# A change to a kernel

A Trainium2 kernel in raw Bass. Each change is traced through the code before it is run; then its result is given, and at the end why.

## The inputs

From the reference program:

~~~python
D_MODEL = 2048
BATCH = 1
SEQ = 256
DEPTH = 2
RET_HEADS = 4
RET_HEAD_DIM = D_MODEL // 8
RET_V_DIM = D_MODEL // 8
RET_W = RET_HEADS * RET_HEAD_DIM
RET_VW = RET_HEADS * RET_V_DIM
RET_CHUNK = 128
ROPE_BASE = 10000.0
LRU_W = D_MODEL // 2
LRU_BLOCKS = 8
LRU_BW = LRU_W // LRU_BLOCKS
LRU_CONV = 4
LRU_C = 8.0
MOBA_HEADS = 16
MOBA_HEAD_DIM = D_MODEL // MOBA_HEADS
MOBA_W = MOBA_HEADS * MOBA_HEAD_DIM
MOBA_BLOCK = 256
MOBA_TOPK = 3
MOBA_QCHUNK = 32
REL_BUCKETS = 32
REL_MAX_DIST = 128
D_FF = 11 * D_MODEL // 4
FFN_CONV = 3
EPS = 1e-6
EV_IN = 3 * RET_W + RET_VW + 2 * LRU_W
EV_CAT = RET_VW + LRU_W
OD_IN = 3 * MOBA_W
kernel_name = "hybrid_retention_rglru_moba_convffn"
_drawn_inputs = setup_inputs
def setup_inputs(seed: int = 0) -> dict:
    key = jax.random.key(seed)
    ks = jax.random.split(key, 24)
    ne = (DEPTH + 1) // 2
    no = DEPTH // 2
    f32 = jnp.float32
    def nrm(k, shape, fan):
        return jax.random.normal(k, shape, f32) * (fan ** -0.5)
    def gain(k, shape):
        return 1.0 + 0.02 * jax.random.normal(k, shape, f32)
    def small(k, shape):
        return 0.01 * jax.random.normal(k, shape, f32)
    u = jax.random.uniform(ks[11], (ne, LRU_W), f32, minval=0.9, maxval=0.999)
    p = u ** (1.0 / LRU_C)
    lam = jnp.log(p) - jnp.log1p(-p)
    return {
        "x": jax.random.normal(ks[0], (BATCH, SEQ, D_MODEL), f32),
        "norm_mix": gain(ks[1], (DEPTH, D_MODEL)),
        "norm_ffn": gain(ks[2], (DEPTH, D_MODEL)),
        "ev_w_in": nrm(ks[3], (ne, D_MODEL, EV_IN), D_MODEL),
        "ret_norm": gain(ks[4], (ne, RET_VW)),
        "lru_conv_w": nrm(ks[5], (ne, LRU_CONV, LRU_W), LRU_CONV),
        "lru_conv_b": small(ks[6], (ne, LRU_W)),
        "lru_w_a": nrm(ks[7], (ne, LRU_BLOCKS, LRU_BW, LRU_BW), LRU_BW),
        "lru_b_a": small(ks[8], (ne, LRU_W)),
        "lru_w_i": nrm(ks[9], (ne, LRU_BLOCKS, LRU_BW, LRU_BW), LRU_BW),
        "lru_b_i": small(ks[10], (ne, LRU_W)),
        "lru_lambda": lam,
        "ev_w_out": nrm(ks[12], (ne, EV_CAT, D_MODEL), EV_CAT),
        "od_w_in": nrm(ks[13], (no, D_MODEL, OD_IN), D_MODEL),
        "q_norm": gain(ks[14], (no, MOBA_HEAD_DIM)),
        "k_norm": gain(ks[15], (no, MOBA_HEAD_DIM)),
        "od_w_out": nrm(ks[16], (no, MOBA_W, D_MODEL), MOBA_W),
        "rel_bias": 0.1 * jax.random.normal(ks[17], (REL_BUCKETS, MOBA_HEADS), f32),
        "ffn_w_up": nrm(ks[18], (DEPTH, D_MODEL, 2 * D_FF), D_MODEL),
        "ffn_conv_w": nrm(ks[19], (DEPTH, FFN_CONV, 2 * D_FF), FFN_CONV),
        "ffn_conv_b": small(ks[20], (DEPTH, 2 * D_FF)),
        "ffn_w_down": nrm(ks[21], (DEPTH, D_FF, D_MODEL), D_FF),
    }
def setup_inputs(seed=0):
    import zlib
    import numpy as np
    out = dict(_drawn_inputs(seed))
    spreads = {}
    factors = {'norm_ffn': 2.71,
     'ret_norm': 6.013,
     'lru_conv_b': 2.689,
     'lru_b_a': 64.0,
     'lru_b_i': 54.247,
     'q_norm': 8.0,
     'k_norm': 8.0,
     'rel_bias': 26.333,
     'ffn_conv_b': 5.542}
    for name, (base, spread) in spreads.items():
        noise = np.random.default_rng([zlib.crc32(name.encode()), seed]).standard_normal(out[name].shape)
        drawn = base * np.exp(spread * noise) if base else spread * noise
        out[name] = __import__('jax').numpy.asarray(drawn.astype(out[name].dtype))
    for name, factor in factors.items():
        out[name] = (out[name] * factor).astype(out[name].dtype)
    return out
~~~

## The kernel

This version passes the check below. Parts that the changes do not touch are left out, as marked.

~~~python
import numpy as np
import concourse.bass as bass
from concourse import mybir
F32, F32R = mybir.dt.float32, mybir.dt.float32r
ALU, ACT, AX = mybir.AluOpType, mybir.ActivationFunctionType, mybir.AxisListType
P = 128
D = 2048
S = 256
KT = D // P
D_FF = 11 * D // 4
FT = D_FF // P
NB = 512
BT = NB // P
CT = 2
RING = 4
WARM = 14
LINE = 512
KC = KT // CT
# ... lines 19 to 24 stand in the diff
LRU_TAPS, FFN_TAPS = 4, 3
HEADS, HEAD_DIM = 16, 128
REL_BUCKETS, REL_MAX_DIST = 32, 128
MASKED = -1e30
LOG1P_TERMS = 10
PARAM_FIELDS = [("gain", 4 * KT), ("ret_norm", 8), ("lru_conv_w", LRU_TAPS * 8), ("lru_conv_b", 8),
                ("lru_b_a", 8), ("lru_b_i", 8), ("lru_lambda", 8), ("q_norm", 1), ("k_norm", 1),
# ... lines 32 to 43 left out
ODD_BANKS = [0, 6, 2] + [4, 6, 0] * 3
# ... lines 45 to 51 left out
class Phase:
    def __init__(self, layer):
        self.layer = layer
        self.n_in = layer * LAYER_BLOCKS
        self.n_out = self.n_in + INB
        self.n_up = self.n_out + OUTB
        self.n_down = self.n_up + 2 * PAIRS
        self.q_in = layer * LAYER_TURNS
        self.q_out = self.q_in + INB * KC // RING
# ... lines 61 to 70 stand in the diff
    def __init__(self, eng, sem):
        self.eng, self.sem, self.base, self.n = eng, sem, 0, 0
    def __call__(self, instruction):
        self.n += 1
        instruction.then_inc(self.sem, 1)
    def sync(self):
        self.eng.wait_ge(self.sem, self.base + self.n)
def spread(ap, n):
    return bass.AP(ap.tensor, ap.offset, [ap.ap[0], [0, n], ap.ap[1]])
def build(nc, x_t, params, w_gates, rope, decay, rel_bias, buckets, identity,
          w_in0, w_out0, w_up0, w_down0, w_in1, w_out1, w_up1, w_down1, out_t):
    w_in, w_out = (w_in0, w_in1), (w_out0, w_out1)
    w_up, w_down = (w_up0, w_up1), (w_down0, w_down1)
    phases = (Phase(0), Phase(1))
    at = [(nc.sbuf_base + LINE - 1) // LINE * LINE]
    def place(name, shape, dtype=F32, offset=None):
        size = int(np.prod(shape[1:])) * 4
        if offset is None:
            offset = at[0]
            at[0] += (size + 31) // 32 * 32
        return nc.alloc_sbuf_tensor_at(name, shape, dtype, offset=offset), offset
    raw, _ = place("raw", [P, RING, CT, NB])
    w_hi, _ = place("w_hi", [P, RING, CT, NB], F32R)
    w_lo, _ = place("w_lo", [P, RING, CT, NB], F32R)
    x_res, _ = place("x_res", [P, KT, S])
    xs, _ = place("xs", [P, KT, 2, S], F32R)
# ... lines 97 to 104 stand in the diff
    sumsq, _ = place("sumsq", [P, S])
    rstd, _ = place("rstd", [P, S + 2])
    par, _ = place("par", [P, N_PARAMS])
    lru_c, _ = place("lru_c", [P, 8])
    small, _ = place("small", [P, 4, 8])
    qk_small, _ = place("qk_small", [P, 4, 8])
    assert at[0] <= nc.sbuf_usable_end, (at[0], nc.sbuf_usable_end)
# ... lines 112 to 114 left out
    def work(name, shape, offset=None):
        if offset is None:
            offset = ws[0]
# ... lines 118 to 120 left out
    xc, _ = work("xc", [P, 8, S])
    gl_gelu, _ = work("gl_gelu", [P, 8, S])
    lru_t, lru_t_at = work("lru_t", [P, BT, S])
    lru_w, _ = work("lru_w", [P, BT, S])
    rope_t, _ = work("rope_t", [P, 2, S])
    decay_t, _ = work("decay_t", [P, RET_HEADS, S])
    rq, _ = work("rq", [P, BT, S])
    rk, _ = work("rk", [P, BT, S])
    rv, rv_at = work("rv", [P, 2, NB])
    ret_gate, _ = work("ret_gate", [P, BT, S])
    rot_a, _ = work("rot_a", [P, BT, S])
    rot_b, _ = work("rot_b", [P, BT, S])
    gates_w, _ = work("gates_w", [P, 2, 8, P], rv_at)
    ret_s, _ = work("ret_s", [P, 2, 3 * P], lru_t_at)
    ret_o, ret_sq = rot_b, rot_a
    ws[0] = act_at + 16 * 2 * S * 4
    bias, _ = work("bias", [P, HEADS, S])
    aq, _ = work("aq", [P, 2, BT, S])
    ak, _ = work("ak", [P, 2, BT, S])
    av, _ = work("av", [P, 2, 2, NB])
    probs, _ = work("probs", [P, BT, 3 * P])
    probs_t, _ = work("probs_t", [P, BT, 3 * P])
    att_sq, _ = work("att_sq", [P, BT, S])
    sq_hi, _ = place("sq_hi", [P, BT, S], F32R, buf_g_at)
    sq_lo, _ = place("sq_lo", [P, BT, S], F32R, buf_v_at)
    rel_ext, _ = place("rel_ext", [P, HEADS], F32, act_at)
    bucket_t, _ = place("bucket_t", [P, 3 * P], F32, act_at + 64)
    line, _ = place("line", [P, 3 * P], F32, act_at + 64 + 3 * P * 4)
    bias_line = nc.dram_tensor("bias_line", (HEADS, 3 * P), F32, kind="Internal").ap()
    ps = nc.alloc_psum_tensor("ps", [P, 8, NB], F32)
    def sem(name):
        return nc.alloc_semaphore(name)
    landed = [sem(f"landed{s}") for s in range(RING)]
    hi_ready, lo_ready, chunk_used = sem("hi_ready"), sem("lo_ready"), sem("chunk_used")
    cross_copied, acc_drained, normed = sem("cross_copied"), sem("acc_drained"), sem("normed")
    cross_half, half_drained = sem("cross_half"), sem("half_drained")
    first_loaded, gain_loaded = sem("first_loaded"), sem("gain_loaded")
# ... lines 158 to 168 stand in the diff
    line_done, line_copied, line_stored = sem("line_done"), sem("line_copied"), sem("line_stored")
    bias_loaded = sem("bias_loaded")
    xc_first, xc_ready = sem("xc_first"), sem("xc_ready")
    gelu_gl = sem("gelu_gl")
    gates_done, gates_read, lru_tanh, lru_sqrt = sem("gates_done"), sem("gates_read"), sem("lru_tanh"), sem("lru_sqrt")
    mix_prod, mix_hi, mix_lo = sem("mix_prod"), sem("mix_hi"), sem("mix_lo")
    rot_ready, gate_silu = sem("rot_ready"), sem("gate_silu")
    ret_scored, ret_s_ready, ret_out = sem("ret_scored"), sem("ret_s_ready"), sem("ret_out")
    ret_squared, ret_copied, ret_summed, ret_rsq, ret_stat_read = (
        sem("ret_squared"), sem("ret_copied"), sem("ret_summed"), sem("ret_rsq"), sem("ret_stat_read"))
    ret_sq_hi, ret_split = sem("ret_sq_hi"), sem("ret_split")
    ones_rounded = sem("ones_rounded")
    qk_squared, qk_rsq, qk_stat_read, qk_scaled, qk_turned, qk_ready = (
        sem("qk_squared"), sem("qk_rsq"), sem("qk_stat_read"), sem("qk_scaled"), sem("qk_turned"), sem("qk_ready"))
    scored, negmax_ready, exp_done, probs_ready = (
        sem("scored"), sem("negmax_ready"), sem("exp_done"), sem("probs_ready"))
    turned, turned_copied, pv_done = sem("turned"), sem("turned_copied"), sem("pv_done")
    x_turned, x_natural = sem("x_turned"), sem("x_natural")
# ... lines 187 to 192 stand in the diff
    def tiles(bank, n=4):
        return ps[:, bank:bank + (n + 1) // 2, :].rearrange("p b (u s) -> p (b u) s", s=S)[:, 0:n, :]
    qk_raw = [buf[:, :, :].rearrange("p (t u) s -> p t (u s)", t=2) for buf in (buf_g, buf_v)]
    qk_sum, qk_mean, qk_root, qk_tmp = (qk_small[:, k, :] for k in range(4))
    def chunk_end(q, c):
        return RING * q + c + 1
    MIX_ORDER = ([4, 5, 6, 7, 0, 1, 2, 3], list(range(KC)))
    block = nc.Block()
    block.__enter__()
    @block.sync
    def _(sp):
        def load(w, q, c, cols, rows):
            s = c % RING
            turn = q + c // RING
            if not (isinstance(turn, int) and turn == 0):
# ... lines 208 to 213 stand in the diff
                for c in range(KC):
                    if (l, b, c) == (0, 0, 0):
                        for u, landing in enumerate((tile_landed, landed[0])):
                            sp.dma_start(raw[:, 0, u, :], w_in[0][u * P:(u + 1) * P, col:col + NB]).then_inc(landing, 16)
                        continue
                    if (l, b, c) == (0, 0, 5):
                        sp.dma_start(par[:, 4 * KT:], params[:, 4 * KT:]).then_inc(const_loaded, 16)
                    load(w_in[l], ph.q_in + 2 * b, c, slice(col, col + NB), c)
                    if (l, b) == (0, 0) and c in (1, 3, 4):
                        j = (1, 3, 4).index(c) + 1
                        part = slice(j * BT, (j + 1) * BT)
                        sp.dma_start(x_res[:, part, :], x_t[:, part, :]).then_inc(x_loaded[j], 16)
# ... lines 226 to 239 stand in the diff
                for c in DOWN_TAIL:
                    load(w_down[l], ph.q_down, FC * b + c, cols, c)
        for t in range(2):
            sp.wait_ge(last_added, t + 1)
            sp.dma_start(out_t[:, t, (OUTB - 1) * NB:], x_nat[:, OUTB - 1, t, :]).then_inc(last_stored, 16)
        sp.wait_ge(last_stored, 16 * 2)
# ... lines 246 to 252 stand in the diff
        pool.wait_ge(chunk_used, KC - 1)
        pool.dma_start(gates_w[:, :, :, :], w_gates).then_inc(work_loaded, 16)
        pool.dma_start(rope_t[:, :, :], rope).then_inc(work_loaded, 16)
        pool.dma_start(decay_t[:, :, :], decay).then_inc(work_loaded, 16)
        pool.dma_start(ident[:, :], identity).then_inc(work_loaded, 16)
        pool.wait_ge(line_copied, 1)
        pool.dma_start(bias_line[:, :], line[0:HEADS, :]).then_inc(line_stored, 16)
        pool.wait_ge(line_stored, 16)
        pool.wait_ge(chunk_used, RING * LAYER_TURNS)
        hankel = bass.AP(bias_line.tensor, 0, [[1, P], [3 * P, HEADS], [1, S]])
        pool.dma_start(bias[:, :, :], hankel).then_inc(bias_loaded, 16)
        for b in range(OUTB - 1):
            pool.wait_ge(acc_drained, phases[1].n_down + b + 1)
            pool.dma_start(out_t[:, :, b * NB:(b + 1) * NB], x_nat[:, b, :, :]).then_inc(stored, 16)
        pool.wait_ge(stored, 16 * (OUTB - 1))
    @block.scalar
    def _(eng):
        act_f = nc.scalar.activation
        step = Steps(eng, act_step)
        eng.dma_start(par[:, 0:4 * KT], params[:, 0:4 * KT]).then_inc(gain_loaded, 16)
        eng.dma_start(x_res[:, 0:CT, :], x_t[:, 0:CT, :]).then_inc(first_loaded, 16)
        eng.dma_start(x_res[:, CT:BT, :], x_t[:, CT:BT, :]).then_inc(x_loaded[0], 16)
        eng.wait_ge(consts_set, 1)
        act_f(ones_r[:, :], ones[:, :], ACT.Copy).then_inc(ones_rounded, 1)
        def split(q, c):
            s, turn = c % RING, q + c // RING
            eng.wait_ge(landed[s], 16 * (turn + 1))
            if not (isinstance(turn, int) and turn == 0):
                eng.wait_ge(chunk_used, RING * (turn - 1) + s + 1)
            act_f(w_hi[:, s, :, :], raw[:, s, :, :], ACT.Copy).then_inc(hi_ready, 1)
        def copy_cross(n, used, group, halved=False):
            eng.wait_ge(chunk_used, used)
            if not (isinstance(n, int) and n == 0):
                eng.wait_ge(acc_drained, n)
            if halved:
                act_f(cross[:, 0:2, :], ps[:, 4 * group:4 * group + 2, S:2 * S], ACT.Copy).then_inc(cross_half, 1)
                act_f(cross[:, 2:4, :], ps[:, 4 * group + 2:4 * group + 4, S:2 * S], ACT.Copy).then_inc(cross_copied, 1)
            else:
# ... lines 291 to 297 stand in the diff
            eng.wait_ge(ss_added, 3 * norm + max(j - 1, 0))
            dst = buf_g if j else buf_v
            act_f(dst[:, :, :], x_res[:, j * BT:(j + 1) * BT, :], ACT.Square).then_inc(squared, 1)
        def split_x_pair(c):
            for t in range(CT * c, CT * (c + 1)):
                ins = act_f(xs[:, t, 0, :], x_res[:, t, :], ACT.Copy, scale=param("gain", t))
            ins.then_inc(first_hi, 1)
        def residual(stage, j, n, used, group, norm):
            if stage == 2:
                copy_cross(n, used, group)
            if stage == 3 and norm is not None:
                eng.wait_ge(acc_drained, n + 1)
                split_x(j, norm)
        def stats(norm):
# ... lines 312 to 335 stand in the diff
        def conv_b_at(layer, half, j, t):
            base = PARAM_AT["ffn_conv_b"] + layer * 2 * FT + half * FT + t
            return par[:, bass.ds(base + j * BT, 1)]
        def lru_conv_first(half):
            eng.wait_ge(normed, half + 1)
            for t in range(BT):
                k = half * BT + t
                ins = act_f(xc[:, k, :], h[:, t, :], ACT.Identity, scale=param("lru_conv_w", (LRU_TAPS - 1) * 8 + k),
                            bias=param("lru_conv_b", k))
# ... lines 345 to 361 left out
        def lru_root(half):
            eng.wait_ge(lru_tanh, half + 1)
            act_f(buf_g[:, :, :], lru_t[:, :, :], ACT.Sqrt, scale=-1.0).then_inc(lru_sqrt, 1)
        def mix_split(k, first_tile, src):
# ... lines 366 to 368 left out
            act_f(act[:, first_tile:first_tile + BT, 0, :], src, ACT.Copy).then_inc(mix_hi, 1)
        def gelu_branch(half):
            eng.wait_ge(normed, 3 + half)
            act_f(gl_gelu[:, half * BT:(half + 1) * BT, :], h[:, :, :], ACT.Gelu_apprx_tanh).then_inc(gelu_gl, 1)
        def silu_gate(grp):
            eng.wait_ge(normed, (7, 10)[grp])
            act_f(ret_gate[:, :, :], h[:, :, :], ACT.Silu).then_inc(gate_silu, 1)
        def ret_square(grp):
            eng.wait_ge(ret_out, grp + 1)
            act_f(ret_sq[:, :, :], tiles(RET_OUT_BANK[grp]), ACT.Square).then_inc(ret_squared, 1)
# ... lines 379 to 394 left out
        def qk_copy(i, is_k):
            eng.wait_ge(qk_turned, 2 * i + is_k + 1)
            act_f((ak if is_k else aq)[:, i % 2, :, :], tiles(ODD_BANKS[3 * i + is_k]), ACT.Copy,
                  scale=param("k_norm" if is_k else "q_norm")).then_inc(qk_ready, 1)
# ... lines 399 to 455 left out
        for ph in phases:
            l = ph.layer
            post = odd_post if l else even_post
            for b in range(INB):
                if (l, b) == (0, 1):
                    eng.wait_ge(const_loaded, 16)
                for c in range(KC):
                    if (l, b, c) == (0, 0, 0):
# ... lines 464 to 469 left out
                        act_f(w_hi[:, 0, 1, :], raw[:, 0, 1, :], ACT.Copy).then_inc(hi_ready, 1)
# ... lines 471 to 480 left out
                    if (l, b, c) == (0, 0, 5):
                        eng.wait_ge(line_done, 1)
                        act_f(line[0:HEADS, :], ps[0:HEADS, 5, 0:3 * P], ACT.Copy).then_inc(line_copied, 1)
                    if (l, b, c) == (0, 1, 4):
                        eng.wait_ge(lam_abs, 1)
                        act_f(small[:, 1, :], small[:, 0, :], ACT.Exp, scale=-1.0).then_inc(lam_exp, 1)
# ... lines 487 to 496 left out
            for c in range(KC):
                split(ph.q_up, c)
                residual(c, 3, ph.n_out + 3, RING * ph.q_up, 1, 2 * l + 1)
                if l and c in (5, 7):
                    for j in (c - 5, c - 4):
                        eng.wait_ge(x_turned, j + 1)
                        eng.wait_ge(xs_lo, 4 * (2 * l) + j + 1)
                        banks = ps[:, TURN_BANK[j]:TURN_BANK[j] + 2, :]
                        act_f(x_nat[:, j, :, :], banks, ACT.Copy).then_inc(x_natural, 1)
            for c in range(KC):
                split(ph.q_up + 2, c)
                if c == 0:
                    stats(2 * l + 1)
                mlp_post(c, ph, 0, 0)
# ... lines 511 to 527 stand in the diff
                for c in DOWN_TAIL:
                    split(ph.q_down, FC * b + c)
    @block.tensor
    def _(pe):
        mm = nc.tensor.matmul
        def chunk_products(q, c, src, kt, group, first, last, drained=None, tile_wait=None):
            s, turn = c % RING, q + c // RING
            if tile_wait is not None:
                pe.wait_ge(tile_wait, 1)
            else:
                pe.wait_ge(lo_ready, RING * turn + s + 1)
            for u in range(CT):
                if tile_wait is not None and u == 1:
                    pe.wait_ge(lo_ready, 1)
                rhs = src[:, bass.ds(kt + u, 1), :, :].rearrange("p t a s -> p (t a s)")
                def hi(m):
                    return mm(ps[:, 4 * group + m, :], w_hi[:, s, u, m * P:(m + 1) * P], rhs,
                              start=first and u == 0, stop=False)
                def lo(m):
                    return mm(ps[:, 4 * group + m, 0:S], w_lo[:, s, u, m * P:(m + 1) * P], rhs[:, 0:S],
                              start=False, stop=last and u == CT - 1)
                for m in range(0, BT, 2):
                    if drained is not None and (u, m) == (0, BT // 2):
                        pe.wait_ge(acc_drained, drained)
                    hi(m)
                    hi(m + 1)
                    lo(m)
                    ins = lo(m + 1)
            ins.then_inc(chunk_used, 1)
        def chunk_rows(q, c, kt, bank, first, last, tail):
            s, turn = c % RING, q + c // RING
            pe.wait_ge(lo_ready, RING * turn + s + 1)
            for t, u in ([(t, u) for t in range(2) for u in range(CT)] if tail else [(t, u) for u in range(CT) for t in range(2)]):
                x_hi, x_lo = (act[:, kt + u, a, t * P:(t + 1) * P] for a in range(2))
# ... lines 562 to 567 left out
            if not tail:
                ins.then_inc(chunk_used, 1)
        def turn_x(j):
            if j >= 2:
                pe.wait_ge(x_natural, 4 - j)
            banks = ps[:, TURN_BANK[j]:TURN_BANK[j] + 2, :]
# ... lines 574 to 577 left out
        def chunk_values(q, c, bank, first, last):
            s, turn = c % RING, q + c // RING
            pe.wait_ge(lo_ready, RING * turn + s + 1)
            for u in range(CT):
                for t in range(2):
                    x_hi, x_lo = (xs[:, CT * (c % KC) + u, a, t * P:(t + 1) * P] for a in range(2))
                    out = ps[:, bank + t, :]
                    mm(out, x_hi, w_hi[:, s, u, :], start=first and u == 0, stop=False)
                    mm(out, x_hi, w_lo[:, s, u, :], start=False, stop=False)
                    ins = mm(out, x_lo, w_hi[:, s, u, :], start=False, stop=last and u == CT - 1)
            ins.then_inc(chunk_used, 1)
# ... lines 589 to 648 left out
        def qk_turn(i, is_k):
            pe.wait_ge(qk_scaled, 2 * i + is_k + 1)
            to = tiles(ODD_BANKS[3 * i + is_k])
# ... lines 652 to 696 left out
        for _ in range(WARM):
            mm(ps[:, 7, 0:P], ones[:, :], ones[:, :], start=True, stop=True)
        for ph in phases:
# ... lines 700 to 702 left out
            for b in range(INB):
                for c in range(KC):
# ... lines 705 to 714 left out
                    if c == 0 and l == 0 and EVEN_GROUPS.index(group) < b:
# ... lines 716 to 719 left out
                        else:
                            pe.wait_ge(acc_drained, same[-1] + 1)
                    if c == 0 and l and b < 4:
                        pe.wait_ge(acc_drained, ph.n_in + b - 1)
# ... lines 724 to 729 left out
                    else:
                        chunk_products(ph.q_in + 2 * b, c, xs, CT * c, group, c == 0, c == KC - 1, drained,
                                       tile_lo if (l, b, c) == (0, 0, 0) else None)
            for b in range(OUTB):
                for c in range(KC):
                    if b == 0:
                        extra(INB, c)
                    if c == 0:
                        pe.wait_ge(acc_drained, ph.n_out + (b if b == 0 and l else b - 1))
# ... lines 739 to 745 left out
            for half in range(2):
                for c in range(KC):
                    if half == 0 and c % 2 == 0:
                        pe.wait_ge(xs_lo, 4 * (2 * l) + c // 2 + 1)
                    if c == 0:
                        pe.wait_ge(acc_drained, ph.n_up + half - 1)
                    if l and half == 0 and c in (4, 6):
                        pe.wait_ge(acc_drained, ph.n_up)
                        turn_x(c - 4)
                        turn_x(c - 3)
                    if l and half == 0 and c == 7:
                        pe.wait_ge(x_natural, 4)
                    if half == 0 and c == 7:
                        pe.wait_ge(acc_drained, ph.n_up)
# ... lines 760 to 771 stand in the diff
                straight = isinstance(t, int)
                chunk_products(ph.q_down + t, FC * b + i, act, CT * RING * t + CT * i, b % 2,
                               straight and i == 0, straight and i == FC - 1)
            for b in range(OUTB):
                if l == 0:
                    pe.wait_ge(acc_drained, ph.n_down + b - 1)
                else:
                    pe.wait_ge(acc_drained, ph.n_down + b // 2 - 1)
                if l:
                    for c in range(FC):
                        if b == 0 and c % 2 == 0:
                            pe.wait_ge(act_lo, PAIRS + c // 2 + 1)
# ... lines 784 to 793 left out
    def _(eng):
        v = nc.vector
        stt, tt, ts = v.scalar_tensor_tensor, v.tensor_tensor, v.tensor_scalar
        step = Steps(eng, dve_step)
        def split(q, c):
            s, turn = c % RING, q + c // RING
            eng.wait_ge(hi_ready, RING * turn + s + 1)
            tt(w_lo[:, s, :, :], raw[:, s, :, :], w_hi[:, s, :, :].bitcast(F32), ALU.subtract).then_inc(lo_ready, 1)
        def drain_normed(n, n_cross, n_normed, group, dst, halved=None):
            if halved in HALVED:
                k = HALVED.index(halved) + 1
                eng.wait_ge(cross_half, k)
                step.sync()
                tt(dst[:, 0:2, :], ps[:, 4 * group:4 * group + 2, 0:S], cross[:, 0:2, :], ALU.add).then_inc(half_drained, 1)
                eng.wait_ge(cross_copied, n_cross)
                tt(dst[:, 2:4, :], ps[:, 4 * group + 2:4 * group + 4, 0:S], cross[:, 2:4, :],
                   ALU.add).then_inc(acc_drained, 1)
                eng.wait_ge(half_drained, k)
            else:
                eng.wait_ge(cross_copied, n_cross)
                step.sync()
                tt(dst, ps[:, 4 * group:4 * group + 4, 0:S], cross[:, :, :], ALU.add).then_inc(acc_drained, 1)
            eng.wait_ge(acc_drained, n + 1)
            tt(dst, dst, spread(rstd[:, 0:S], BT), ALU.mult).then_inc(normed, 1)
            eng.wait_ge(normed, n_normed)
        def drain_values(n, used, bank, dst):
            eng.wait_ge(chunk_used, used)
            step.sync()
            step(ts(dst[:, 0, :], ps[:, bank, :], rstd[:, S:S + 1], None, ALU.mult))
            ts(dst[:, 1, :], ps[:, bank + 1, :], rstd[:, S + 1:S + 2], None, ALU.mult).then_inc(acc_drained, 1)
            eng.wait_ge(acc_drained, n + 1)
        def add_residual(j, n, n_cross, group):
            eng.wait_ge(cross_copied, n_cross)
            x = x_res[:, j * BT:(j + 1) * BT, :]
            step.sync()
            step(tt(x, x, cross[:, :, :], ALU.add))
            step.sync()
            tt(x, x, ps[:, 4 * group:4 * group + 4, 0:S], ALU.add).then_inc(acc_drained, 1)
            eng.wait_ge(acc_drained, n + 1)
# ... lines 833 to 840 stand in the diff
            for t in range(CT * c, CT * (c + 1)):
                ins = stt(out=xs[:, t, 1, :], in0=x_res[:, t, :], scalar=param("gain", t),
                          in1=xs[:, t, 0, :].bitcast(F32), op0=ALU.mult, op1=ALU.subtract)
            ins.then_inc(first_lo, 1)
        def sum_squares(j, norm):
            if j == 0:
                return
            eng.wait_ge(squared, 4 * norm + j + 1)
            step.sync()
            if j < 3:
                tt(buf_v[:, :, :], buf_v[:, :, :], buf_g[:, :, :], ALU.add).then_inc(ss_added, 1)
                eng.wait_ge(ss_added, 3 * norm + j)
            if j == 2:
                if norm:
                    eng.wait_ge(rstd_ready, norm)
# ... lines 856 to 858 left out
            if j == 3:
                step(tt(buf_g[:, 0:2, :], buf_g[:, 0:2, :], buf_g[:, 2:4, :], ALU.add))
                step.sync()
                tt(stat_sum, buf_g[:, 0, :], buf_g[:, 1, :], ALU.add).then_inc(ss_added, 1)
                eng.wait_ge(ss_added, 3 * norm + 3)
                tt(sumsq[:, :], sumsq[:, :], stat_sum, ALU.add).then_inc(ss_ready, 1)
                eng.wait_ge(ss_ready, norm + 1)
# ... lines 866 to 878 left out
        def stats(norm):
            eng.wait_ge(stat_summed, norm + 1)
            step.sync()
            ts(stat_v, ps[:, 4, 0:S + 2], 1.0 / D, EPS, ALU.mult, ALU.add).then_inc(stat_read, 1)
            eng.wait_ge(stat_read, norm + 1)
        def stats_newton(norm):
            eng.wait_ge(stat_rsq, norm + 1)
            newton(stat_y, stat_v, rstd[:, :])
            stt(out=rstd[:, :], in0=rstd[:, :], scalar=1.5, in1=stat_y, op0=ALU.add, op1=ALU.mult).then_inc(rstd_ready, 1)
# ... lines 888 to 920 stand in the diff
            base = PARAM_AT["ffn_conv_w"] + (layer * FFN_TAPS + tap) * 2 * FT + half * FT + t
            return par[:, bass.ds(base + j * BT, 1)]
        def lru_constant(part):
            lam = par[:, PARAM_AT["lru_lambda"]:PARAM_AT["lru_lambda"] + 8]
            a, y, s, z = (small[:, k, :] for k in range(4))
            if part == 0:
                step(ts(z, lam, -1.0, None, ALU.mult))
                step.sync()
                tt(a, lam, z, ALU.max).then_inc(lam_abs, 1)
# ... lines 930 to 945 left out
            if part == 3:
# ... lines 947 to 952 left out
                ts(lru_c[:, :], a, -4.0, None, ALU.mult).then_inc(lru_c_ready, 1)
# ... lines 954 to 1126 left out
        def logits(i):
# ... lines 1128 to 1139 left out
            ts(small[:, 1, :], small[:, 0, :], -1.0, None, ALU.mult).then_inc(negmax_ready, 1)
# ... lines 1141 to 1152 left out
        def odd_post(b, stage):
# ... lines 1154 to 1163 left out
            if (b, stage) in ((3, 4), (6, 4), (9, 4), (12, 2)):
                logits(i - 1)
            if (b, stage) in ((3, 7), (6, 7), (9, 7), (12, 3)):
                normalise(i - 1)
            if (b, stage) in ((4, 7), (7, 7), (10, 7), (12, 6)):
                k = (4, 7, 10, 12).index(b)
                eng.wait_ge(mix_hi, 4 + k + 1)
# ... lines 1171 to 1176 stand in the diff
            for b in range(INB):
                if (l, b) == (0, 1):
                    eng.wait_ge(const_loaded, 16)
                for c in range(KC):
                    if (l, b, c) == (0, 0, 0):
                        split_x_pair(0)
                        eng.wait_ge(tile_hi, 1)
                        tt(w_lo[:, 0, 0, :], raw[:, 0, 0, :], w_hi[:, 0, 0, :].bitcast(F32), ALU.subtract).then_inc(tile_lo, 1)
                        eng.wait_ge(hi_ready, 1)
                        tt(w_lo[:, 0, 1, :], raw[:, 0, 1, :], w_hi[:, 0, 1, :].bitcast(F32), ALU.subtract).then_inc(lo_ready, 1)
# ... lines 1187 to 1208 left out
                        residual(c, b - 1, ph.n_out + b - 1, ph.cross_out + b, (b - 1) % 2, 2 * l + 1)
            for c in range(KC):
                split(ph.q_up, c)
                residual(c, 3, ph.n_out + 3, ph.cross_up, 1, 2 * l + 1)
                if c == 7:
                    stats(2 * l + 1)
            for c in range(KC):
                split(ph.q_up + 2, c)
                if c == 1:
                    stats_newton(2 * l + 1)
                mlp_post(c, ph, 0, 0)
            entered, per_pair = step.n, 2 * (2 * BT - 1)
            with eng.Fori(1, PAIRS) as j:
# ... lines 1222 to 1237 stand in the diff
                    elif c == 2:
                        eng.wait_ge(chunk_used, RING * ph.q_down + FC * b)
# ... lines 1240 to 1245 stand in the diff
                for c in DOWN_TAIL:
                    split(ph.q_down, FC * b + c)
        for t in range(2):
            x = x_nat[:, OUTB - 1, t, :]
            eng.wait_ge(tail_done, t + 1)
            tt(x, x, ps[:, 2 * (OUTB - 1) + t, :], ALU.add).then_inc(last_added, 1)
    block.__exit__(None, None, None)
def tables():
    half = RET_DIM // 2
# ... lines 1255 to 1267 left out
    return rope, decay.transpose(1, 0, 2).astype(np.float32), buckets, np.eye(P, dtype=np.float32)
def kernel(**inputs):
# ... lines 1270 to 1274 left out
    gain = np.concatenate([a["norm_mix"][0], a["norm_ffn"][0], a["norm_mix"][1], a["norm_ffn"][1]])
# ... lines 1276 to 1295 left out
~~~

## The check

Each version is built for the chip and then run in the instruction-level simulator with its race detector on. The run must end, and the outputs must be finite and agree with the reference within bounds. A version can fail by a data race, a semaphore race, a deadlock, NaN or inf, wrong values, a read of memory that it has not written, or a refusal by the build. The simulator fills memory that was never written with NaN and refuses most reads of bytes that still belong to an earlier tile.

## Change 1, to the kernel above

~~~diff
--- before.py
+++ after.py
@@ -19,6 +19,8 @@
 FC = FT // CT
 DOWN_HEAD, DOWN_TURNS, DOWN_TAIL = range(2 * RING), (2, FC // RING), range(FC // RING * RING, FC)
 PAIRS = D_FF // NB
+SQ = 32
+QUADS = P // SQ
 OUTB = D // NB
 EPS = 1e-6
 RET_HEADS, RET_DIM = 4, 256
@@ -61,10 +63,10 @@
         self.q_up = self.q_out + OUTB * KC // RING
         self.q_down = self.q_up + 2 * PAIRS * KC // RING
         own_in = 10 if layer == 0 else 0
-        self.cross_in = layer * (10 + OUTB + 2 * PAIRS + OUTB)
+        self.cross_in = layer * (10 + OUTB + OUTB)
         self.cross_out = self.cross_in + own_in
         self.cross_up = self.cross_out + OUTB
-        self.cross_down = self.cross_up + 2 * PAIRS
+        self.cross_down = self.cross_up
         self.normed_in = layer * (10 + 2 * PAIRS)
         self.normed_up = self.normed_in + own_in
 class Steps:
@@ -97,8 +99,10 @@
     act, act_at = place("act", [P, FT, 2, S], F32R)
     cross, _ = place("cross", [P, BT, S])
     h, _ = place("h", [P, BT, S])
-    buf_g, buf_g_at = place("buf_g", [P, BT, S])
-    buf_v, buf_v_at = place("buf_v", [P, BT, S])
+    pad_g, buf_g_at = place("pad_g", [P, BT, S + 2])
+    pad_v, buf_v_at = place("pad_v", [P, BT, S + 2])
+    buf_g, _ = place("buf_g", [P, BT, S], F32, buf_g_at)
+    buf_v, _ = place("buf_v", [P, BT, S], F32, buf_v_at)
     ident, _ = place("ident", [P, P])
     ones, _ = place("ones", [P, P])
     ones_r, _ = place("ones_r", [P, P], F32R)
@@ -158,11 +162,12 @@
     tile_landed, tile_hi, tile_lo, tail_done = sem("tile_landed"), sem("tile_hi"), sem("tile_lo"), sem("tail_done")
     x_loaded = [sem(f"x_loaded{j}") for j in range(4)]
     const_loaded, bias_tables_loaded, work_loaded = sem("const_loaded"), sem("bias_tables_loaded"), sem("work_loaded")
-    consts_set = sem("consts_set")
+    consts_set, pads_set = sem("consts_set"), sem("pads_set")
     first_hi, first_lo, xs_hi, xs_lo = sem("first_hi"), sem("first_lo"), sem("xs_hi"), sem("xs_lo")
     squared, ss_added, ss_ready = sem("squared"), sem("ss_added"), sem("ss_ready")
     stat_summed, stat_read, stat_rsq, rstd_ready = sem("stat_summed"), sem("stat_read"), sem("stat_rsq"), sem("rstd_ready")
     dve_step, act_step = sem("dve_step"), sem("act_step")
+    moved = sem("moved")
     tap_first, conv_done, gelu_done = sem("tap_first"), sem("conv_done"), sem("gelu_done")
     prod_ready, act_hi, act_lo = sem("prod_ready"), sem("act_hi"), sem("act_lo")
     lam_abs, lam_exp, lru_c_ready = sem("lam_abs"), sem("lam_exp"), sem("lru_c_ready")
@@ -187,6 +192,17 @@
     stored, last_added, last_stored = sem("stored"), sem("last_added"), sem("last_stored")
     x_nat = x_res[:, :, :].rearrange("p (j t) s -> p j (t s)", j=OUTB).rearrange("p j (h n) -> p j h n", h=2)
     TURN_BANK = (4, 6, 6, 4)
+    flip = cross[:, :, :].rearrange("p b s -> p (b s)")
+    flip_by_seq = flip.rearrange("p (j t r) -> p t j r", t=2, r=SQ)
+    flip_quads = flip.rearrange("p (g n) -> p g n", g=QUADS)
+    h_quads = h[:, :, :].rearrange("p b s -> p (b s)").rearrange("p (i n) -> p i n", i=QUADS)
+    h_tiles = h_quads.rearrange("p i (k n) -> p i k n", k=BT)
+    def x_seq(ap):
+        return ap.rearrange("p (i t r) -> p t i r", t=2, r=SQ)
+    def xs_seq(ap):
+        return ap.rearrange("p (t i r) -> p t i r", t=2, r=SQ)
+    def by_quad(ap):
+        return ap.rearrange("p (i n) -> p i n", i=QUADS)
     def param(name, k=0):
         c = PARAM_AT[name] + k
         return par[:, c:c + 1]
@@ -208,6 +224,11 @@
                 sp.wait_ge(lo_ready, RING * (turn - 1) + s + 1)
             src = w[bass.ds(rows * (CT * P), CT * P), cols].rearrange("(t p) n -> p t n", p=P)
             sp.dma_start(raw[:, s, :, :], src).then_inc(landed[s], 16)
+        def move(n, i):
+            if i == 0:
+                sp.wait_ge(acc_drained, n + 1)
+            for g in range(QUADS):
+                sp.dma_start(h_quads[g * SQ:(g + 1) * SQ, i, :], flip_quads[i * SQ:(i + 1) * SQ, g, :]).then_inc(moved, 16)
         for ph in phases:
             l = ph.layer
             for b, (_, _, col) in enumerate(ODD_BLOCKS if l else EVEN_BLOCKS):
@@ -226,14 +247,29 @@
             for b in range(OUTB):
                 for c in range(KC):
                     load(w_out[l], ph.q_out + 2 * b, c, slice(b * NB, (b + 1) * NB), MIX_ORDER[l][c])
-            with sp.Fori(0, PAIRS) as j:
+            for half in range(2):
+                for c in range(KC):
+                    load(w_up[l], ph.q_up + 2 * half, c, slice(half * D_FF, half * D_FF + NB), c)
+                    if half and c >= 6:
+                        move(ph.n_up, c - 6)
+            with sp.Fori(1, PAIRS) as j:
                 for half in range(2):
                     for c in range(KC):
                         load(w_up[l], ph.q_up + 4 * j + 2 * half, c, bass.ds(j * NB + half * D_FF, NB), c)
+                        if c < 2:
+                            move(ph.n_up + 2 * j + half - 2, 2 + c)
+                        if c >= 6:
+                            move(ph.n_up + 2 * j + half - 1, c - 6)
             for b in range(OUTB):
                 cols = slice(b * NB, (b + 1) * NB)
-                for c in DOWN_HEAD:
+                for c in range(FC) if b == 0 else DOWN_HEAD:
                     load(w_down[l], ph.q_down, FC * b + c, cols, c)
+                    if b == 0 and c in (0, 1, 8, 9):
+                        move(ph.n_down - 2 + c // 8, 2 + c % 8)
+                    if b == 0 and c in (6, 7):
+                        move(ph.n_down - 1, c - 6)
+                if b == 0:
+                    continue
                 with sp.Fori(*DOWN_TURNS) as t:
                     for i in range(RING):
                         load(w_down[l], ph.q_down + t, FC * b + i, cols, RING * t + i)
@@ -246,7 +282,10 @@
     @block.gpsimd
     def _(pool):
         nc.gpsimd.memset(ones[:, :], 1.0).then_inc(consts_set, 1)
+        nc.gpsimd.memset(pad_g[:, BT - 1, S:], 0.0).then_inc(pads_set, 1)
+        nc.gpsimd.memset(pad_v[:, BT - 1, S:], 0.0).then_inc(pads_set, 1)
         pool.wait_ge(consts_set, 1)
+        pool.wait_ge(pads_set, 2)
         nc.gpsimd.memset(rel_ext[REL_BUCKETS:REL_BUCKETS + 1, :], MASKED).then_inc(consts_set, 1)
         pool.dma_start(rel_ext[0:REL_BUCKETS, :], rel_bias).then_inc(bias_tables_loaded, 16)
         pool.dma_start(bucket_t[0:REL_BUCKETS + 1, :], buckets).then_inc(bias_tables_loaded, 16)
@@ -291,7 +330,10 @@
                 act_f(cross[:, :, :], ps[:, 4 * group:4 * group + 4, S:2 * S], ACT.Copy).then_inc(cross_copied, 1)
         def split_x(j, norm):
             for t in range(j * BT, (j + 1) * BT):
-                ins = act_f(xs[:, t, 0, :], x_res[:, t, :], ACT.Copy, scale=param("gain", norm * KT + t))
+                to, x = xs[:, t, 0, :], x_res[:, t, :]
+                if norm % 2:
+                    to, x = xs_seq(to), x_seq(x)
+                ins = act_f(to, x, ACT.Copy, scale=param("gain", norm * KT + t))
             ins.then_inc(xs_hi, 1)
             square_x(j, norm)
         def square_x(j, norm):
@@ -312,24 +354,22 @@
             eng.wait_ge(stat_read, norm + 1)
             act_f(stat_y, stat_v, ACT.Abs_reciprocal_sqrt).then_inc(stat_rsq, 1)
         def mlp_post(stage, ph, half, j):
-            n, k = ph.n_up + 2 * j + half, ph.layer * 2 * PAIRS + 2 * j + half
-            buf = buf_v if half else buf_g
-            if stage == 2:
-                copy_cross(n, chunk_end(ph.q_up + 4 * j + 2 * half, KC - 1), half)
-            if stage == 3:
+            k = ph.layer * 2 * PAIRS + 2 * j + half
+            pad = pad_v if half else pad_g
+            if stage == 8:
                 eng.wait_ge(normed, ph.normed_up + 2 * j + half + 1)
                 for t in range(BT):
                     w = conv_at(ph.layer, FFN_TAPS - 1, half, j, t)
                     b = conv_b_at(ph.layer, half, j, t)
-                    ins = act_f(buf[:, t, :], h[:, t, :], ACT.Identity, scale=w, bias=b)
+                    ins = act_f(by_quad(pad[:, t, 0:S]), h_tiles[:, :, t, :], ACT.Identity, scale=w, bias=b)
                 ins.then_inc(tap_first, 1)
-            if stage == 6 and half == 0:
+            if stage == 11 and half == 0:
                 eng.wait_ge(conv_done, k + 1)
-                act_f(buf_g[:, :, :], buf_g[:, :, :], ACT.Gelu_apprx_tanh).then_inc(gelu_done, 1)
-            if stage == 7 and half == 1:
+                act_f(pad_g[:, :, 0:S], pad_g[:, :, 0:S], ACT.Gelu_apprx_tanh).then_inc(gelu_done, 1)
+            if stage == 12 and half == 1:
                 g = ph.layer * PAIRS + j
                 eng.wait_ge(prod_ready, g + 1)
-                act_f(act[:, bass.ds(j * BT, BT), 0, :], buf_v[:, :, :], ACT.Copy).then_inc(act_hi, 1)
+                act_f(act[:, bass.ds(j * BT, BT), 0, :], pad_v[:, :, 0:S], ACT.Copy).then_inc(act_hi, 1)
         def conv_at(layer, tap, half, j, t):
             base = PARAM_AT["ffn_conv_w"] + (layer * FFN_TAPS + tap) * 2 * FT + half * FT + t
             return par[:, bass.ds(base + j * BT, 1)]
@@ -511,17 +551,22 @@
             with eng.Fori(1, PAIRS) as j:
                 for c in range(KC):
                     split(ph.q_up + 4 * j, c)
+                    mlp_post(KC + c, ph, 0, j - 1)
                     mlp_post(c, ph, 1, j - 1)
                 for c in range(KC):
                     split(ph.q_up + 4 * j + 2, c)
+                    mlp_post(KC + c, ph, 1, j - 1)
                     mlp_post(c, ph, 0, j)
             for b in range(OUTB):
-                for c in DOWN_HEAD:
+                for c in range(FC) if b == 0 else DOWN_HEAD:
                     split(ph.q_down, FC * b + c)
                     if b == 0:
+                        mlp_post(KC + c, ph, 0, PAIRS - 1)
                         mlp_post(c, ph, 1, PAIRS - 1)
                     elif l == 0:
                         residual(c, b - 1, ph.n_down + b - 1, RING * ph.q_down + FC * b, (b - 1) % 2, 2)
+                if b == 0:
+                    continue
                 with eng.Fori(*DOWN_TURNS) as t:
                     for i in range(RING):
                         split(ph.q_down + t, FC * b + i)
@@ -760,12 +805,12 @@
                         stats(2 * l + 1)
                     if half == 1 and c == 0:
                         pe.wait_ge(stat_read, 2 * l + 2)
-                    chunk_products(ph.q_up + 2 * half, c, xs, CT * c, half, c == 0, c == KC - 1)
+                    chunk_values(ph.q_up + 2 * half, c, 4 * half, c == 0, c == KC - 1)
             with pe.Fori(1, PAIRS) as j:
                 for half in range(2):
                     pe.wait_ge(acc_drained, ph.n_up + 2 * j + half - 1)
                     for c in range(KC):
-                        chunk_products(ph.q_up + 4 * j + 2 * half, c, xs, CT * c, half, c == 0, c == KC - 1)
+                        chunk_values(ph.q_up + 4 * j + 2 * half, c, 4 * half, c == 0, c == KC - 1)
             def down_chunk(b, t, i):
                 if b == 0 and i % 2 == 0:
                     pe.wait_ge(act_lo, 2 * t + (PAIRS * l + i // 2 + 1))
@@ -833,8 +878,12 @@
         def split_x(j, norm):
             eng.wait_ge(xs_hi, 4 * (norm - 1) + j + 1)
             for t in range(j * BT, (j + 1) * BT):
-                ins = stt(out=xs[:, t, 1, :], in0=x_res[:, t, :], scalar=param("gain", norm * KT + t),
-                          in1=xs[:, t, 0, :].bitcast(F32), op0=ALU.mult, op1=ALU.subtract)
+                operands = [(xs[:, t, 1, :], x_res[:, t, :], xs[:, t, 0, :].bitcast(F32))]
+                if norm % 2:
+                    to, x, x_hi = operands[0]
+                    operands = [(xs_seq(to)[:, k], x_seq(x)[:, k], xs_seq(x_hi)[:, k]) for k in range(2)]
+                for to, x, x_hi in operands:
+                    ins = stt(out=to, in0=x, scalar=param("gain", norm * KT + t), in1=x_hi, op0=ALU.mult, op1=ALU.subtract)
             ins.then_inc(xs_lo, 1)
         def split_x_pair(c):
             eng.wait_ge(first_hi, c + 1)
@@ -888,33 +937,43 @@
             eng.wait_ge(rstd_ready, norm + 1)
         def mlp_post(stage, ph, half, j):
             n, k = ph.n_up + 2 * j + half, ph.layer * 2 * PAIRS + 2 * j + half
-            buf = buf_v if half else buf_g
+            pad = pad_v if half else pad_g
             if stage == 2:
-                drain_normed(n, ph.cross_up + 2 * j + half + 1, ph.normed_up + 2 * j + half + 1, half, h[:, :, :])
-            if stage == 4:
+                eng.wait_ge(chunk_used, chunk_end(ph.q_up + 4 * j + 2 * half, KC - 1))
+                banks = ps[:, 4 * half:4 * half + 2, :].rearrange("p t (j c) -> p t j c", c=SQ)
+                v.transpose(flip_by_seq, banks).then_inc(acc_drained, 1)
+            if stage == 7:
+                eng.wait_ge(moved, 16 * QUADS * QUADS * (k + 1))
+                r = by_quad(rstd[:, 0:S])
+                scale = bass.AP(r.tensor, r.offset, [r.ap[0], r.ap[1], [0, BT], r.ap[2]])
+                tt(h_tiles, h_tiles, scale, ALU.mult).then_inc(normed, 1)
+                eng.wait_ge(normed, ph.normed_up + 2 * j + half + 1)
+            if stage == 9:
                 eng.wait_ge(tap_first, k + 1)
                 for t in range(BT):
-                    step(stt(out=buf[:, t, 1:S], in0=h[:, t, 0:S - 1], scalar=conv_at(ph.layer, 1, half, j, t),
-                             in1=buf[:, t, 1:S], op0=ALU.mult, op1=ALU.add))
-            if stage == 5:
+                    to = by_quad(pad[:, t, 1:S + 1])
+                    step(stt(out=to, in0=h_tiles[:, :, t, :], scalar=conv_at(ph.layer, 1, half, j, t),
+                             in1=to, op0=ALU.mult, op1=ALU.add))
+            if stage == 10:
                 step.sync()
                 for t in range(BT):
-                    ins = stt(out=buf[:, t, 2:S], in0=h[:, t, 0:S - 2], scalar=conv_at(ph.layer, 0, half, j, t),
-                              in1=buf[:, t, 2:S], op0=ALU.mult, op1=ALU.add)
+                    to = by_quad(pad[:, t, 2:S + 2])
+                    ins = stt(out=to, in0=h_tiles[:, :, t, :], scalar=conv_at(ph.layer, 0, half, j, t),
+                              in1=to, op0=ALU.mult, op1=ALU.add)
                     if t < BT - 1:
                         step(ins)
                 ins.then_inc(conv_done, 1)
                 eng.wait_ge(conv_done, k + 1)
-            if half and stage >= 6:
+            if half and stage >= 11:
                 g = ph.layer * PAIRS + j
-                if stage == 6:
+                if stage == 11:
                     eng.wait_ge(gelu_done, g + 1)
-                    tt(buf_v[:, :, :], buf_v[:, :, :], buf_g[:, :, :], ALU.mult).then_inc(prod_ready, 1)
+                    tt(pad_v[:, :, 0:S], pad_v[:, :, 0:S], pad_g[:, :, 0:S], ALU.mult).then_inc(prod_ready, 1)
                     eng.wait_ge(prod_ready, g + 1)
-                if stage == 7:
+                if stage == 13:
                     eng.wait_ge(act_hi, g + 1)
                     tiles_j = bass.ds(j * BT, BT)
-                    tt(act[:, tiles_j, 1, :], buf_v[:, :, :], act[:, tiles_j, 0, :].bitcast(F32),
+                    tt(act[:, tiles_j, 1, :], pad_v[:, :, 0:S], act[:, tiles_j, 0, :].bitcast(F32),
                        ALU.subtract).then_inc(act_lo, 1)
                     eng.wait_ge(act_lo, g + 1)
         def conv_at(layer, tap, half, j, t):
@@ -1171,6 +1230,7 @@
                 part = act[:, k * BT:(k + 1) * BT, :, :]
                 tt(part[:, :, 1, :], tiles(ATT_BANK[k]), part[:, :, 0, :].bitcast(F32), ALU.subtract).then_inc(mix_lo, 1)
         eng.wait_ge(gain_loaded, 16)
+        eng.wait_ge(pads_set, 2)
         for ph in phases:
             l = ph.layer
             post = odd_post if l else even_post
@@ -1222,16 +1282,19 @@
                 step.base = (j - 1) * per_pair
                 for c in range(KC):
                     split(ph.q_up + 4 * j, c)
+                    mlp_post(KC + c, ph, 0, j - 1)
                     mlp_post(c, ph, 1, j - 1)
                 for c in range(KC):
                     split(ph.q_up + 4 * j + 2, c)
+                    mlp_post(KC + c, ph, 1, j - 1)
                     mlp_post(c, ph, 0, j)
                 assert step.n == entered + per_pair
             step.base, step.n = 0, entered + (PAIRS - 1) * per_pair
             for b in range(OUTB):
-                for c in DOWN_HEAD:
+                for c in range(FC) if b == 0 else DOWN_HEAD:
                     split(ph.q_down, FC * b + c)
                     if b == 0:
+                        mlp_post(KC + c, ph, 0, PAIRS - 1)
                         mlp_post(c, ph, 1, PAIRS - 1)
                     elif l == 0:
                         residual(c, b - 1, ph.n_down + b - 1, ph.cross_down + b, (b - 1) % 2, 2)
@@ -1240,6 +1303,8 @@
                         eng.wait_ge(x_natural, OUTB)
                         x = x_nat[:, b - 1, :, :]
                         tt(x, x, ps[:, 2 * (b - 1):2 * b, :], ALU.add).then_inc(acc_drained, 1)
+                if b == 0:
+                    continue
                 with eng.Fori(*DOWN_TURNS) as t:
                     for i in range(RING):
                         split(ph.q_down + t, FC * b + i)
~~~

### Trace

1. Hunks in order.
   - Constants `SQ = 32` and `QUADS = 4` are added.
   - `Phase`: the up blocks leave the `cross_copied` counts, so `cross_down = cross_up`.
   - `pad_g`/`pad_v` of [P, 4, 258], with `buf_g`/`buf_v` laid over them.
   - New semaphores `pads_set` and `moved`.
   - Views `flip*` of `cross`, `h_quads`/`h_tiles` of `h`, and `x_seq`, `xs_seq`, `by_quad`.
   - SP: `move` (16 DMAs per block, `cross` to `h`), up loads peeled for the first pair, down b=0 unrolled.
   - Pool: two memsets of the last pad columns.
   - ACT: permuted `split_x`; `mlp_post` stages renumbered to 8, 11 and 12.
   - PE: the up projection uses `chunk_values` on banks 4*half and 4*half+1.
   - DVE: permuted `split_x`; a transpose at stage 2, scaling at 7, taps at 9 and 10, products at 11 and 13; loops carry `KC + c`.

2. Sequence permutation. `x_seq` reads "(i t r) -> t i r" and `xs_seq` writes "(t i r)". Sequence 64i+32t+r therefore lands at position 128t+32i+r. `chunk_values` takes `t * P:(t + 1) * P` as stationary, so bank 4*half+t, partition 32i+r holds that position, and column n holds weight column n. ACT and DVE use the same mapping, and only norms 1 and 3 (the FFN ones) are permuted. `square_x` still reads `x_res` in natural order, so `rstd` is natural. This part is consistent.

3. Is the transpose legal, and where does it write? The Trainium skill's VectorE page gives a DVE transpose of independent 32×32 blocks, and its PSUM page lets VectorE read PSUM. The input is `banks`, [P, 2, 16, 32] with column 32j+c. The output `flip_by_seq` has free offset 64j+32t+r. After it, `flip[32i+c, 64j+32t+r]` holds column 32j+c at sequence 64i+32t+r. There are 1024 elements on both sides. The skill does not say which dtypes the transpose takes.

4. Do the moves put features where the rest expects them? `flip_quads` is "p (g n) -> p g n" with g=4, so n=256, which is four consecutive j: j=4g+k. The copy is `h_quads[g * SQ:(g + 1) * SQ, i, :]` from `flip_quads[i * SQ:(i + 1) * SQ, g, :]`. With `h_tiles` (k, n=64), partition 32g+c, tile k receives column 32(4g+k)+c = 128g+32k+c.
   - Example: g=0, k=1, c=0 places column 32 at partition 0, tile 1.
   - Example: g=1, k=0, c=0 places column 128 at partition 32, tile 0.

5. What did partition p, tile k hold before? The removed `chunk_products` used `w_hi[:, s, u, m * P:(m + 1) * P]` into `ps[:, 4 * group + m, :]`, so it held column 128k+p. For partition 32g+c that is 128k+32g+c. The two agree only where g=k, which is 4 of the 16 (g, k) pairs.

6. Could another operand be permuted to match? The w_up load still takes columns `half * D_FF, ... + NB` as they lie, and `chunk_values` takes all 512 in order. `conv_at` and `conv_b_at` still address `base + j * BT` with t added, one value per partition. The w_down load still uses "(t p) n -> p t n", and the diff leaves the host function alone. Lines 1276 to 1295 are left out, but whatever host layout exists made the old pairing of column 128k+p with (p, k) right. The same layout therefore cannot suit the new pairing. Gate and value are permuted alike, so their product still pairs. But 12 of 16 blocks get another feature's taps and bias, and meet another feature's w_down rows. That yields finite, wrong FFN outputs in both layers.

7. Correlated question: is anything met earlier, such as a deadlock of the moves? First trip: `move(n_up, 0)` follows the load of half 1, c=6. That load waits for `lo_ready` of c=2, and DVE transposes right after splitting c=2. Moves 2 and 3 follow the next loads c=0 and 1, which wait for the splits of c=4 and 5. DVE blocks on `moved` only after `split` of c=7, so both are reachable.
   Middle trip j=5: half 0 issues moves 2 and 3 of n_up+8, then 0 and 1 of n_up+9. Half 1 issues moves 2 and 3 of n_up+9, then 0 and 1 of n_up+10.
   Last: down b=0 issues n_down-2 at c=0, 1, then n_down-1 at c=6, 7, 8, 9. DVE waits for that at c=7, and the loads of c=8, 9 need splits 4, 5. No cycle.

8. Can `moved` be met by other increments? Each block adds 4·4·16=256, and the wait is `16 * QUADS * QUADS * (k + 1)`. The next block's first move waits for `acc_drained` n+1. That transpose follows DVE's stage 7 wait for all earlier moves. Closed by the full count.

9. Overwrites. Does the next transpose overwrite `cross` under a DMA? It comes after stage 7 of the previous block in DVE order. Does the next move overwrite `h` under a reader? ACT's stage 8 is covered by `tap_first`, and DVE's stages 9 and 10 end with `eng.wait_ge(conv_done, k + 1)` before the next stage 2, since `mlp_post(KC + c, ...)` is called first. ACT's later down copies into `cross` follow its own `normed` wait, which follows the last moves.

10. Pads. The taps write to column 257 of each tile. `pad[3, 256:258]` is elements 1030 and 1031, beyond `buf_g`'s 1024, and is zeroed by Pool with `eng.wait_ge(pads_set, 2)` on DVE. Pads of tiles 0 to 2 are elements 256 to 773, already written through `buf_g` by the squares. They gather finite leftovers that `0:S` reads never see. ACT's rewrite of `pad_g` waits for a `normed` that follows the product.

11. Counts. Stage 9 makes 4 steps and stage 10 makes 3. Two halves give 14, equal to `per_pair = 2 * (2 * BT - 1)`. `cross_in` for layer 1 is 10+4+4, matching the copies that remain. Down b=0 unrolls 22 chunks, so half 1 reaches stage 13 at c=13. PE chunk 20 needs the 11th `act_lo` of the layer, and DVE's split 13 needs only chunk 9 used. No stall.

12. PSUM. PE before pair j, half 0 waits for `n_up + 2 * j - 1`, the transpose of banks 0 and 1. Half 1 uses banks 4 and 5 likewise; in the first pair, `stat_read` clears bank 4. `start` is issued once per bank, at u=0 with c=0.

13. Weighing. Ordering, counts and shapes hold. The remaining risk of a refusal is the transpose operand, on which no printed rule bears. The feature order in step 4 is wrong on every schedule: the move groups j as 4g+k while the parameters and w_down need 4k+g. The forecast is a run that ends with finite outputs that disagree with the reference.

Verdict before the run: it gives wrong values (chance of passing: 6 in 100).

### Result

The version read memory that it had not written, or went out of bounds.

~~~text
RuntimeError: Attempt to read data for sbuf tensor pad_g_57 (id: 14) accessed memory that's potentially conflicting with
  - buf_g_59 (line 93, 
~~~

## Why change 1 failed

Another version passed the same check. Against the failing version:

~~~diff
--- before.py
+++ after.py
@@ -193,7 +193,8 @@
     x_nat = x_res[:, :, :].rearrange("p (j t) s -> p j (t s)", j=OUTB).rearrange("p j (h n) -> p j h n", h=2)
     TURN_BANK = (4, 6, 6, 4)
     flip = cross[:, :, :].rearrange("p b s -> p (b s)")
-    flip_by_seq = flip.rearrange("p (j t r) -> p t j r", t=2, r=SQ)
+    flip_by_seq = flip.rearrange("p (g k t r) -> p t g k r", g=QUADS, t=2, r=SQ)
+    flip_from = ps[:, :, :].rearrange("p b (k g c) -> p b g k c", g=QUADS, c=SQ)
     flip_quads = flip.rearrange("p (g n) -> p g n", g=QUADS)
     h_quads = h[:, :, :].rearrange("p b s -> p (b s)").rearrange("p (i n) -> p i n", i=QUADS)
     h_tiles = h_quads.rearrange("p i (k n) -> p i k n", k=BT)
@@ -282,10 +283,7 @@
     @block.gpsimd
     def _(pool):
         nc.gpsimd.memset(ones[:, :], 1.0).then_inc(consts_set, 1)
-        nc.gpsimd.memset(pad_g[:, BT - 1, S:], 0.0).then_inc(pads_set, 1)
-        nc.gpsimd.memset(pad_v[:, BT - 1, S:], 0.0).then_inc(pads_set, 1)
         pool.wait_ge(consts_set, 1)
-        pool.wait_ge(pads_set, 2)
         nc.gpsimd.memset(rel_ext[REL_BUCKETS:REL_BUCKETS + 1, :], MASKED).then_inc(consts_set, 1)
         pool.dma_start(rel_ext[0:REL_BUCKETS, :], rel_bias).then_inc(bias_tables_loaded, 16)
         pool.dma_start(bucket_t[0:REL_BUCKETS + 1, :], buckets).then_inc(bias_tables_loaded, 16)
@@ -940,8 +938,9 @@
             pad = pad_v if half else pad_g
             if stage == 2:
                 eng.wait_ge(chunk_used, chunk_end(ph.q_up + 4 * j + 2 * half, KC - 1))
-                banks = ps[:, 4 * half:4 * half + 2, :].rearrange("p t (j c) -> p t j c", c=SQ)
-                v.transpose(flip_by_seq, banks).then_inc(acc_drained, 1)
+                step(v.transpose(flip_by_seq[:, 0], flip_from[:, 4 * half]))
+                v.transpose(flip_by_seq[:, 1], flip_from[:, 4 * half + 1]).then_inc(acc_drained, 1)
+                eng.wait_ge(acc_drained, n + 1)
             if stage == 7:
                 eng.wait_ge(moved, 16 * QUADS * QUADS * (k + 1))
                 r = by_quad(rstd[:, 0:S])
@@ -1230,7 +1229,6 @@
                 part = act[:, k * BT:(k + 1) * BT, :, :]
                 tt(part[:, :, 1, :], tiles(ATT_BANK[k]), part[:, :, 0, :].bitcast(F32), ALU.subtract).then_inc(mix_lo, 1)
         eng.wait_ge(gain_loaded, 16)
-        eng.wait_ge(pads_set, 2)
         for ph in phases:
             l = ph.layer
             post = odd_post if l else even_post
@@ -1276,8 +1274,13 @@
                 split(ph.q_up + 2, c)
                 if c == 1:
                     stats_newton(2 * l + 1)
+                if c == 3:
+                    step.sync()
+                    for pad in (pad_g, pad_v):
+                        v.memset(pad[:, :, S:], 0.0).then_inc(pads_set, 1)
+                    eng.wait_ge(pads_set, 2 * (l + 1))
                 mlp_post(c, ph, 0, 0)
-            entered, per_pair = step.n, 2 * (2 * BT - 1)
+            entered, per_pair = step.n, 2 * 2 * BT
             with eng.Fori(1, PAIRS) as j:
                 step.base = (j - 1) * per_pair
                 for c in range(KC):
~~~

Each `act_f` of stage 8 writes `pad[:, t, 0:S]`, so columns 256 and 257 of each pad tile keep what was there. A tile is 258 elements wide, so in `pad_g` tiles 0, 1 and 2 those columns are flat elements 256–257, 514–515 and 772–773. All lie inside the 1024 elements of `buf_g`, which shares `buf_g_at` and was written by the squares. Pool's memset covers only `pad_g[:, BT - 1, S:]`, elements 1030–1031.

At stage 9 the tap takes `to = by_quad(pad[:, t, 1:S + 1])` as `in1` too. It therefore reads column 256, bytes last written as `buf_g`. The message names `pad_g` and `buf_g`; that the read is tile 0 of this tap is likely, since the text is cut. The deciding rule is the check's: most reads of bytes that belong to another tile are refused.

The repair drops Pool's memsets and runs `v.memset(pad[:, :, S:], 0.0)` on DVE after `stats_newton`, once per layer, because layer 1's squares overwrite the columns again. This gives the columns an owner and a value. Only the checker objects: Gelu, the product and both `act` writes read `0:S`, and each tap sends a column only to itself, so the stale values reach no output. The kernel before the change wrote `buf[:, t, 1:S]` and had no such columns.

The trace in hindsight. Step 10 visited the place and closed it wrongly. It noted that the pads of tiles 0 to 2 were "already written through `buf_g` by the squares" and accepted "finite leftovers that `0:S` reads never see". That covers the later consumers but not the tap itself, whose `in1=to` reads columns 1 to 256 at stage 9 and 2 to 257 at stage 10. It also took bytes written under one name as readable under another, though the check states the refusal. Its range "256 to 773" is really three pairs of elements.

Steps 4 to 6 describe a separate fault that the run stopped short of: columns grouped as 128g+32k+c where the weights need 128k+32g+c. Not run, but the arithmetic stands. The passing version does not have it: `flip_from` splits the bank as "(k g c)" and `flip_by_seq` writes "(g k t r)". The wrong values would have come only after this read, so the ranking in step 13 was also wrong, as was its claim that the transpose operand was the remaining risk of a refusal.

To carry over. When a tile gains padding columns over another name's bytes, check every in-place operand that reads those columns, and find who last wrote each of them under that name; that the result is later ignored does not satisfy the checker.
